# A change to a kernel

A Trainium2 kernel in Tile for eight cores. Each change is traced through the code before it is run; then its result is given, and at the end why.

## The inputs

From the reference program:

~~~python
D_MODEL = 2048
BATCH = 1
SEQ = 256
DEPTH = 2
N_MEM = 256
NUM_MIXERS = 2
N_A = (DEPTH + 1) // 2
N_B = DEPTH // 2
MIX_WIDTH = (3 * D_MODEL) // 4
XA_HEADS = 4
XA_WIDTH = D_MODEL - MIX_WIDTH
XA_DIM = XA_WIDTH // XA_HEADS
HGRN_HEAD_DIM = 128
HGRN_HEADS = MIX_WIDTH // HGRN_HEAD_DIM
GLA_HEADS = 4
GLA_KEY_WIDTH = MIX_WIDTH // 2
GLA_DK = GLA_KEY_WIDTH // GLA_HEADS
GLA_DV = MIX_WIDTH // GLA_HEADS
GLA_GATE_RANK = 16
GLA_GATE_NORMALIZER = 16.0
CHUNK = 64
D_FF = ((8 * D_MODEL // 3 + 255) // 256) * 256
EPS = 1e-6
HGRN_IN = 4 * MIX_WIDTH + XA_WIDTH
GLA_IN = 2 * GLA_KEY_WIDTH + 2 * MIX_WIDTH + GLA_GATE_RANK + XA_WIDTH
kernel_name = "hgrn2_gla_interleaved_memxattn_trunk"
_drawn_inputs = setup_float32
def setup_float32(seed: int = 0) -> dict:
    key = jax.random.key(0)
    ks = jax.random.split(key, 20)
    f32 = jnp.float32
    def nrm(k, shape, scale):
        return jax.random.normal(k, shape, f32) * scale
    def gain(k, shape):
        return 1.0 + 0.02 * jax.random.normal(k, shape, f32)
    return {
        "x": jax.random.normal(ks[0], (BATCH, SEQ, D_MODEL), f32),
        "mem": jax.random.normal(ks[1], (BATCH, N_MEM, D_MODEL), f32),
        "norm_mix": gain(ks[2], (DEPTH, D_MODEL)),
        "norm_ffn": gain(ks[3], (DEPTH, D_MODEL)),
        "norm_mem": gain(ks[4], (D_MODEL,)),
        "norm_final": gain(ks[5], (D_MODEL,)),
        "hgrn_w_in": nrm(ks[6], (N_A, D_MODEL, HGRN_IN), D_MODEL ** -0.5),
        "hgrn_lb_logits": nrm(ks[7], (N_A, MIX_WIDTH), 0.5),
        "hgrn_onorm": gain(ks[8], (N_A, HGRN_HEAD_DIM)),
        "gla_w_in": nrm(ks[9], (N_B, D_MODEL, GLA_IN), D_MODEL ** -0.5),
        "gla_w_gk": nrm(ks[10], (N_B, GLA_GATE_RANK, GLA_KEY_WIDTH), GLA_GATE_RANK ** -0.5),
        "gla_b_gk": nrm(ks[11], (N_B, GLA_KEY_WIDTH), 0.01),
        "gla_onorm": gain(ks[12], (N_B, GLA_DV)),
        "w_mem_kv": nrm(ks[13], (DEPTH, D_MODEL, 2 * XA_WIDTH), D_MODEL ** -0.5),
        "w_out": nrm(ks[14], (DEPTH, D_MODEL, D_MODEL), D_MODEL ** -0.5),
        "w_gate_up": nrm(ks[15], (DEPTH, D_MODEL, 2 * D_FF), D_MODEL ** -0.5),
        "w_down": nrm(ks[16], (DEPTH, D_FF, D_MODEL), D_FF ** -0.5),
    }
def setup_float32(seed=0):
    import zlib
    import numpy as np
    out = dict(_drawn_inputs(seed))
    spreads = {}
    factors = {'norm_ffn': 2.727,
     'norm_mem': 8.0,
     'norm_final': 7.528,
     'hgrn_onorm': 4.132,
     'gla_b_gk': 25.355,
     'gla_onorm': 40.937}
    for name, (base, spread) in spreads.items():
        noise = np.random.default_rng([zlib.crc32(name.encode()), seed]).standard_normal(out[name].shape)
        drawn = base * np.exp(spread * noise) if base else spread * noise
        out[name] = __import__('jax').numpy.asarray(drawn.astype(out[name].dtype))
    for name, factor in factors.items():
        out[name] = (out[name] * factor).astype(out[name].dtype)
    return out
def setup_inputs():
    return {k: jnp.asarray(v).astype(jnp.bfloat16) for k, v in setup_float32(0).items()}
~~~

## The kernel

This version passes the check below. Parts that the changes do not touch are left out, as marked.

~~~python
import concourse.bass as bass
from concourse import mybir
from concourse.masks import make_identity
BF = mybir.dt.bfloat16
F32 = mybir.dt.float32
ALU = mybir.AluOpType
AF = mybir.ActivationFunctionType
AX = mybir.AxisListType.X
D = 2048
T = 128
KT = 16
MIXW = 1536
FF = 704
EPS = 1e-6
ALL = [list(range(8))]
PIECE = 1024
HOP = 140
class Op:
    def __init__(self, eng, name, fn, args, kw):
        self.eng, self.fn, self.args, self.kw, self.ready = eng, fn, args, kw, None
        if "out" in kw:
            outs, rest = [kw["out"]], list(args)
# ... lines 23 to 47 left out
def span(a):
    name, sz = a.tensor.name, 4 if a.dtype == F32 else 2
    if not isinstance(a.offset, int):
        return name, 0, 1 << 30
    lo = a.offset % a.ap[0][0] if a.ap[0][0] else a.offset
    return name, lo * sz, (lo + sum(st * (n - 1) for st, n in a.ap[1:]) + 1) * sz
class Token:
    count = 0
    def __init__(self):
        Token.count += 1
        self.tensor, self.name = self, f"token{Token.count}"
class Eng:
    def __init__(self, obj, eng):
        self.obj, self.eng = obj, eng
    def __getattr__(self, name):
        fn = getattr(self.obj, name)
        return lambda *a, **k: Op(self.eng, name, fn, a, k)
class Alloc:
    def __init__(self, tag, shape, name, dt=F32, reserve=0):
        self.tag, self.shape, self.name, self.dt, self.reserve = tag, shape, name, dt, reserve
class Sched:
    def __init__(self, psum):
        self.psum, self.live, self.freed = psum, {t: 0 for t in psum}, {t: [0] for t in psum}
        self.tag, self.free_at, self.wr, self.rd, self.ev, self.th, self.n = {}, {}, {}, {}, {}, [], 0
        self.free_at["DMA"], self.now = 1000, 0
        self.depth = 1060 * 1024
        self.cols, self.sent, self.wait = {}, {}, {}
    def load(self, o, n, small):
        t0 = max(self.free_at["DMA"], self.now + 1300)
        t = t0 + n / 333 * (2 if small else 1)
        self.free_at["DMA"] = t
        nm, lo, hi = span(o)
        self.wr.setdefault(nm, []).append((lo, hi, t + 900, "DMA"))
    def fire(self, name):
        self.ev[name] = self.now
    def spawn(self, prio, gen):
        self.n += 1
        th = {"p": prio, "n": self.n, "g": gen, "t": self.now, "x": None}
        self.step(th, None, True)
    def release(self, ap):
        nm = ap.tensor.name
        tag = self.tag.pop(nm)
        self.live[tag] -= 1
        self.freed[tag].append(max([r[2] for r in self.rd.get(nm, [])] + [r[2] for r in self.wr.get(nm, [])] + [0]))
    def step(self, th, val, first=False):
        try:
            x = next(th["g"]) if first else th["g"].send(val)
        except StopIteration:
            if not first:
                self.th.remove(th)
            return
        th["x"] = x
        if first:
            self.th.append(th)
    def ready(self, op, t):
        for nm, lo, hi in op.src:
            for a, b, e, g in self.wr.get(nm, ()):
                if a < hi and lo < b:
                    t = max(t, e + (HOP if g != op.eng else 0))
        for nm, lo, hi in op.outs:
            for rec in (self.wr, self.rd):
                for a, b, e, g in rec.get(nm, ()):
                    if a < hi and lo < b and g != op.eng:
                        t = max(t, e + HOP)
        return t
# ... lines 113 to 147 left out
    def run(self):
        while self.th:
            cand = []
            for th in self.th:
# ... lines 152 to 155 left out
                elif isinstance(x, Alloc):
                    if self.live[x.tag] + x.reserve < self.psum[x.tag][1]:
                        cand.append((th["t"], th, None))
                else:
# ... lines 160 to 169 left out
            elif isinstance(x, Alloc):
                pool, k = self.psum[x.tag]
                ap = pool.tile(x.shape, x.dt, name=x.name, tag=x.tag) if pool else Token()
# ... lines 173 to 190 left out
def input_shard_spec():
    return {}
def kernel(tc, ins, outs):
# ... lines 194 to 204 left out
    with ExitStack() as es:
        cst = es.enter_context(tc.tile_pool(name="cst", bufs=1))
        wp = es.enter_context(tc.tile_pool(name="wp", bufs=1))
        rp = es.enter_context(tc.tile_pool(name="rp", bufs=1))
        ap_ = es.enter_context(tc.tile_pool(name="act", bufs=1))
        pmm = es.enter_context(tc.tile_pool(name="pmm", bufs=5, space=bass.MemoryType.PSUM))
        psm = es.enter_context(tc.tile_pool(name="psm", bufs=3, space=bass.MemoryType.PSUM))
        wdmas = []
        def wdma(o, i):
            n = 2
            for d in o.shape:
                n *= d
            ins_ = nc.sync.dma_start(out=o, in_=i)
            S.load(o, n, i.ap[-1][1] * 2 < 512)
            wdmas.append((ins_, n))
            tot = 0
            for d, z in reversed(wdmas):
                tot += z
                if tot > S.depth and d is not ins_:
                    tc.add_manual_dep(ins_.ins, d.ins.name,
                                      mybir.DependencyInfo(mybir.DependencyClass.Sync, mybir.DependencyReason.DATA),
                                      reason="bounded prefetch queue")
                    break
            return ins_
        def act_t(shape, dt, tag, bufs=1):
            return ap_.tile(shape, dt, name=tag, tag=tag, bufs=bufs)
        WAIT = {'Q00': 1150, 'X10': 2600, 'X00': 700, 'P00': 1650, 'Q01': 1400, 'P10': 2600, 'Q10': 1400, 'P01': 700, 'Q02': 1300, 'KVB0': 2200, 'X01': 2600, 'X11': 2700, 'Q11': 1100, 'P02': 600, 'Q03': 1050, 'P11': 900, 'Q12': 370, 'P03': 370, 'Q04': 370, 'X02': 370, 'X12': 370, 'Q13': 370}
        S = Sched({"mm": (pmm, 5), "sm": (psm, 3), "fx": (None, 2)})
        S.wait = WAIT
        mm = Eng(nc.tensor, "PE").matmul
        tr = Eng(nc.tensor, "PE").transpose
        V, A, G = Eng(nc.vector, "DVE"), Eng(nc.scalar, "ACT"), Eng(nc.gpsimd, "POOL")
        def after(ns, op):
            op.late = ns
            return op
        def bc(ap, axis, n):
            u = ap.unsqueeze(axis)
            s = list(u.shape)
            s[axis] = n
            return u.to_broadcast(s)
        xh = []
        for h in range(2):
            t = wp.tile([128, D], BF, name=f"x{h}", tag=f"gu{h}")
# ... lines 248 to 254 left out
        vec = cst.tile([33, 128], BF, name="vec")
# ... lines 256 to 260 left out
        vec2 = cst.tile([12, 128], BF, name="vec2")
        nc.gpsimd.memset(vec2[:], 0.0)
        xo = cst.tile([128, 2, 256], BF, name="xo")
# ... lines 264 to 272 left out
        idf = cst.tile([128, 128], F32, name="idf")
        make_identity(nc, idf[:])
        idb = cst.tile([128, 128], BF, name="idb")
        nc.vector.tensor_copy(idb[:], idf[:])
        onf = cst.tile([128, 128], F32, name="onf")
        nc.gpsimd.memset(onf[:], 1.0)
        onb = cst.tile([128, 128], BF, name="onb")
        nc.gpsimd.memset(onb[:], 1.0)
        epst = cst.tile([128, 1], F32, name="epst")
        nc.gpsimd.memset(epst[:], EPS)
        one1 = cst.tile([128, 1], F32, name="one1")
        nc.gpsimd.memset(one1[:], 1.0)
        reg = cst.tile([128, 8], BF, name="reg")
        nc.gpsimd.memset(reg[:], 0.0)
        reg2 = cst.tile([128, 1], BF, name="reg2")
        nc.vector.tensor_copy(reg2[:], reg[:, bass.ds(par, 1)])
        regp = psm.tile([128, 512], F32, name="regp", tag="sm")
        nc.tensor.matmul(regp[0:8, 0:1], lhsT=reg[:], rhs=reg[:, bass.ds(part, 1)], start=True, stop=True)
        S.warm = lambda o, first: nc.tensor.matmul(o, lhsT=idb[:, 0:o.shape[0]], rhs=onb[:], start=first, stop=first,
                                                   skip_group_check=not first)
        msk = cst.tile([128, 128], F32, name="msk")
# ... lines 294 to 297 left out
        def W(o, i):
            op = Op("SP", "load", wdma, (o, i), {})
            op.src, op.outs, op.cost = [], [], 0
            op.ready = S.free_at["DMA"] - 3200
            return op
        def now(gen):
            try:
                while True:
                    op = next(gen)
                    op.fn(*op.args)
                    if len(wdmas) > 12 and small:
                        o_, i_ = small.pop()
                        nc.sync.dma_start(out=o_, in_=i_)
                        S.load(o_, 40000, False)
            except StopIteration as e:
                return e.value
        def load_win(key, tag, col, width, src, splits=2):
            parts = []
            n = KT // splits
            for s in range(splits):
                t = wp.tile([128, n, width], BF, name=f"{key}_{s}", tag=tag[s] if isinstance(tag, tuple) else f"{tag}_{s}")
                m = min(n, PIECE // width)
                for q in range(0, n, m):
                    q1 = min(q + m, n)
                    yield W(t[:, q:q1], src[(s * n + q) * 128:(s * n + q1) * 128, col].rearrange("(k p) c -> p k c", p=128))
                parts.append(t)
            f = lambda k, lo, hi: parts[k // n][:, k % n, lo:hi]
            f.parts = parts
            return f
        hin = ins["hgrn_w_in"][0]
        c0 = nc.sync.snap(pid * 128 + head * 128)
        def load_w0(nm, off):
            w0[nm] = now(load_win("w0" + nm, "win" + nm, bass.ds(c0 + off, 256), 256, hin))
        load_w0("f", MIXW)
        load_w0("q", 0)
        load_w0("i", 2 * MIXW)
        memr = wp.tile([64, D], BF, name="memr", tag="gu2")
        pair = nc.sync.snap(pid // 4)
        for c_ in range(2):
            cs = slice(c_ * 1024, c_ * 1024 + 1024)
            wdma(memr[:, cs], ins["mem"][0, bass.ds((pid % 4) * 64, 64), cs])
        wk0 = wp.tile([128, KT, 256], BF, name="wk0", tag="dn1")
        memT = wp.tile([128, KT, 64], BF, name="memT", tag="dnx")
        memf = wp.tile([128, KT, 64], F32, name="memf", tag="gu7")
        mscr = wp.tile([64, D], BF, name="mscr", tag="gu3")
        memL = wp.tile([128, KT, 64], BF, name="memL", tag="gu4")
        def load_mat(o, src, col):
            for k0 in range(0, KT, 4):
                yield W(o[:, k0:k0 + 4], src[k0 * 128:(k0 + 4) * 128, col].rearrange("(k p) c -> p k c", p=128))
        wk, wv = [lambda k, lo: wk0[:, k, lo:lo + 128]], []
        def load_kv(l):
            kv = ins["w_mem_kv"][l]
            if l == 0:
                yield from load_mat(wk0, kv, bass.ds(pair * 256, 256))
            else:
                f = yield from load_win("wk1", "winf", bass.ds(pair * 256, 256), 256, kv)
                wk.append(lambda k, lo: f(k, lo, lo + 128))
            g = yield from load_win(f"wv{l}", ("gu5", "gu6") if l == 0 else "winq", bass.ds(pair * 256 + 512, 256), 256, kv)
            wv.append(lambda k, lo: g(k, lo, lo + 128))
        now(load_kv(0))
        w0["x"] = now(load_win("w0x", "winx", bass.ds(head * 128 + 4 * MIXW, 128), 128, hin))
        load_w0("g", 3 * MIXW)
        vc = cst.tile([128, 33], F32, name="vc")
        vc2 = cst.tile([128, 12], F32, name="vc2")
        def vecs():
            ps = yield Alloc("sm", [128, 512], "pvec")
            pv_ = ps.bitcast(BF)[:, 0:33]
            yield tr(pv_, vec[:], idb[0:33, 0:33])
            yield V.tensor_copy(vc[:], pv_)
            S.release(ps)
            S.fire("vc")
        def rs_from_tok(ss_tok, tag, bufs=2, rt=None, n=128, late=0):
            lt = act_t([128, 1], F32, tag + "l")
            yield A.activation(lt[0:n], ss_tok, AF.Ln, bias=epst[0:n], scale=1.0 / D)
            if rt is None:
                rt = act_t([128, 1], F32, tag + "r", bufs)[0:n]
            yield A.activation(rt, lt[0:n], AF.Exp, scale=-0.5)
            dg = act_t([128, 128], F32, "dg", 2)
            yield V.tensor_scalar_mul(dg[0:n, 0:n], idf[0:n, 0:n], rt)
            pb = yield Alloc("sm", [128, 128], "prs")
            yield after(late, mm(pb[:, 0:n], lhsT=onf[0:n, :], rhs=dg[0:n, 0:n], start=True, stop=True))
            rb = act_t([128, n], F32, tag + "b", bufs)
            yield V.tensor_copy(rb[:], pb[:, 0:n])
            S.release(pb)
            return rt, rb
        def gain_T(src, col, hi, lo, done, pr):
            n = [0]
            def low(ps0, ps, g):
                tf = act_t([128, 8, T], F32, "asrc", 2)
                ks = slice(g * 8, g * 8 + 8)
                for k in range(8):
                    yield A.activation(tf[:, k], ps[:, k], AF.Copy, scale=vc[:, col + g * 8 + k:col + g * 8 + k + 1])
                S.release(ps0)
                yield G.tensor_tensor(lo[:, ks, :], tf[:], hi[:, ks, :], ALU.subtract)
                n[0] += 1
                if n[0] == 2:
                    S.fire(done + "lo")
# ... lines 395 to 405 left out
        rt0t = cst.tile([128, 2], F32, name="rt0t")
        xT2 = wp.tile([128, 2, KT, T], BF, name="xT2", tag="dn0")
        xL2 = wp.tile([128, 2, KT, T], BF, name="xL2", tag="wo")
        def xrs(h):
            ss = act_t([128, 1], F32, f"ssx{h}")
            yield A.activation(xL2[:, h].rearrange("p k t -> p (k t)"), xh[h][:], AF.Square, accum_out=ss[:])
            S.fire(f"xsq{h}")
            rt0[h], rb0[h] = yield from rs_from_tok(ss[:], f"rs{h}", rt=rt0t[:, h:h + 1])
            S.fire(f"rs0{h}")
        def xprep(h):
            xT[h] = xT2[:, h]
            yield f"xsq{h}"
            yield from gain_T(xh[h], 0, xT[h], xL2[:, h], f"xT{h}", 12)
# ... lines 419 to 436 left out
        P_, Q_, X_ = [], [], []
        for h in range(2):
            P_.append(rp.tile([128, 8, 2, T], BF, name=f"P{h}"))
            Q_.append(rp.tile([128, 8, 258], BF, name=f"Q{h}"))
            X_.append(rp.tile([128, 8, T], BF, name=f"X{h}"))
        KVB = rp.tile([128, 8, 2, 128], BF, name="KVB")
        cc = es.enter_context(tc.collective(replica_groups=ALL, sems=23, shared_outs=[t[:] for t in P_ + Q_ + X_ + [KVB]]))
        sems = list(cc.sems)
        def send(dst, src, repeat=None, rearrange=None):
            s = sems.pop(0)
            op = Op("POOL", "send", lambda d, x: cc.remote_dma_broadcast_einops(d, x, remote_sem=s, repeat=repeat,
                                                                                 rearrange=rearrange), (dst, src), {})
            n = 2 * 128 * 8 if repeat else 2 * 128
            for d in src.shape[1:]:
                n *= d
            op.outs, op.cost, op.send, op.dur = [], 60, span(dst), n / 360
            inc = yield op
            return s, inc, dst
        def recv(tk):
            op = Op("POOL", "recv", lambda d: cc.wait_inc(tk[0], tk[1], acquire=[d]), (tk[2],), {})
            op.src, op.cost = list(op.outs), 60
            yield op
# ... lines 459 to 462 left out
        V0t = act_t([128, 2, 128], BF, "kvm")
        km = act_t([128, 258], BF, "km")
        nc.gpsimd.memset(km[:, 256:258], 0.0)
        mrs = [None, None]
        def mem_rs():
            yield "xT1"
            ss = act_t([128, 1], F32, "ssm")
            yield A.activation(mscr[:], memr[:], AF.Square, accum_out=ss[0:64])
            mrs[:] = yield from rs_from_tok(ss[0:64], "rm", 1, n=64)
            S.fire("mrs")
        def mem_prep():
            yield "vc"
            yield "xT1"
            ps0 = yield Alloc("mm", [128, 512], "mT")
            ps = ps0.bitcast(BF).rearrange("p (k t) -> p k t", t=64)
            for k in range(KT):
                yield tr(ps[:, k, :], memr[:, k * 128:(k + 1) * 128], idb[0:64, 0:64])
            S.fire("memr")
            yield V.tensor_tensor(memf[:], ps, bc(vc[:, 16:32], 2, 64), ALU.mult)
            S.release(ps0)
            yield A.copy(memT[:], memf[:])
            S.fire("memT")
            yield V.tensor_tensor(memL[:], memf[:], memT[:], ALU.subtract)
            S.fire("memTlo")
        def mem_kv(l):
            mt = memT
            if l == 1:
                yield "xq0"
                yield "kvw0"
                mt = wp.tile([128, KT, 64], BF, name="memT1", tag="winx_0")
                yield G.tensor_copy(mt[:], memT[:])
                S.fire("memT1")
            yield "memT" if l == 0 else "wkv1"
            kp = yield Alloc("mm", [128, 2, 64], f"kp{l}")
            vp = yield Alloc("mm", [128, 2, 64], f"vp{l}")
            def prod(ps, w, m, first, last):
                for u in range(2):
                    for k in range(KT):
                        yield after(2500 if l == 1 and first and u == k == 0 else 0, mm(ps[:, u], lhsT=w(k, u * 128), rhs=m[:, k, :], start=first and u == 0 and k == 0,
                                 stop=last and k == KT - 1, skip_group_check=True))
            yield from prod(kp, wk[l], mt, True, l == 1)
            if l == 0:
                yield from prod(vp, wv[l], memT, True, True)
                yield "memTlo"
                yield from prod(kp, wk[l], memL, False, True)
                S.fire("kvw0")
            yield "mrs"
            rb2 = bc(mrs[1][:], 1, 2)
            two = lambda ap: ap.rearrange("p (u t) -> p u t", u=2)
            if l == 0:
                kf = act_t([128, 128], F32, "htmp")
                yield V.tensor_tensor(two(kf[:]), kp[:], rb2, ALU.mult)
                yield V.tensor_copy(km[:, 0:128], kf[:])
                yield V.tensor_tensor(km[:, 128:256], kf[:], km[:, 0:128], ALU.subtract)
                S.release(kp)
                tkk = yield from send(Q_[0][:], km[:], repeat="R p f -> S p R f")
                vm = act_t([128, 128], BF, "vm")
                yield V.tensor_tensor(two(vm[:]), vp[:], rb2, ALU.mult)
                S.release(vp)
                tkv = yield from send(X_[1][:], vm[:], repeat="R p f -> S p R f")
                tks = [tkk, tkv]
            else:
                kvm = act_t([128, 2, 128], BF, "kvm")
                yield V.tensor_tensor(two(kvm[:, 0]), kp[:], rb2, ALU.mult)
                S.release(kp)
                yield from prod(vp, wv[l], mt, True, True)
                S.fire("kvw1")
                yield V.tensor_tensor(two(kvm[:, 1]), vp[:], rb2, ALU.mult)
                S.release(vp)
                tks = [(yield from send(KVB[:], kvm[:], repeat="R p a f -> S p R a f"))]
            S.fire(f"kvs{l}")
            yield from recv(tks[0])
            quart = lambda ap: ap.rearrange("p (q c) -> p q c", c=64)
            vf = act_t([128, 2, T], BF, "xPT", 1)[:].rearrange("p m t -> p (m t)")
            if l == 0:
                src = lambda o: Q_[0][:, bass.ds(pairv, 4), bass.ds(subv + o, 64)]
                yield V.tensor_tensor(quart(KT0[:]), src(0), src(128), ALU.add)
                S.fire("kv0")
                yield from recv(tks[1])
                yield V.tensor_copy(quart(vf), X_[1][:, bass.ds(pairv, 4), bass.ds(subv, 64)])
            else:
                kvb = KVB[:].rearrange("p r a f -> p r (a f)")
                src = lambda o: kvb[:, bass.ds(pairv, 4), bass.ds(subv + o, 64)]
                yield V.tensor_copy(quart(KT1[:]), src(0))
                S.fire("kv1")
                yield V.tensor_copy(quart(vf), src(128))
            p0 = yield Alloc("sm", [128, 512], "pvT")
            pv_ = p0.bitcast(BF)[:, 0:256].rearrange("p (m d) -> p m d", m=2)
            for m in range(2):
                yield tr(pv_[:, m], vf[:, m * 128:m * 128 + 128], idb[:])
            if l == 0:
                yield V.tensor_copy(V0t[:], pv_)
            else:
                yield V.tensor_copy(Vt1[:, :, 64:128], pv_[:, :, bass.ds(par * 64, 64)])
            S.release(p0)
            S.fire(f"vt{l}")
        def xatt(l, qT, rt, K, vl, lo, dst):
            yield f"kv{l}"
            sc = yield Alloc("sm", [128, 256], "xsc")
            yield mm(sc[:], lhsT=qT[:], rhs=K[:], start=True, stop=True)
            s1 = act_t([128, 1], F32, "xsc1", 2)
            yield V.tensor_scalar_mul(s1[:], rt, 128.0 ** -0.5)
            mx = act_t([128, 1], F32, "xmx", 2)
# ... lines 566 to 580 left out
            PT = act_t([128, 2, T], BF, "xPT", 1)
# ... lines 582 to 589 left out
        def refs(c, nsub):
            return c[:].rearrange("p e (i s) -> p e i s", s=T // nsub)[:, :, :, T // nsub // 2 - 1]
        def decay_k(c, kk, np_, ne, nsub, scl):
            r = refs(c, nsub)
            ks = act_t([np_, ne, nsub, T], BF, "gks")
            for e in range(ne):
                dk = act_t([np_, nsub, T], F32, "gdk")
                for i in range(nsub):
                    yield V.tensor_scalar(dk[:, i], c[:, e], r[:, e, i:i + 1], 60.0 / scl, ALU.subtract, ALU.min)
                yield A.activation(dk[:], dk[:], AF.Exp, scale=scl)
                yield V.tensor_tensor(ks[:, e], dk[:], bc(kk[:, e], 1, nsub), ALU.mult)
            return ks
        def decay_q(c, np_, ne, nsub, scl):
            L = T // nsub
            dq = act_t([np_, ne, T], F32, "gdq")
            yield V.tensor_tensor(dq[:].rearrange("p e (i s) -> p e i s", s=L),
                                  c[:].rearrange("p e (i s) -> p e i s", s=L), bc(refs(c, nsub), 3, L), ALU.subtract)
            yield A.activation(dq[:], dq[:], AF.Exp, scale=-scl)
            return dq
        def decay_state_k(c, kk, np_, ne, scl):
            ncl = act_t([np_, ne], F32, "gncl")
            yield V.tensor_scalar_mul(ncl[:], c[:, :, T - 1], -scl)
            ed = act_t([np_, ne, T], F32, "ged")
            for e in range(ne):
                yield A.activation(ed[:, e], c[:, e], AF.Exp, scale=scl, bias=ncl[:, e:e + 1])
            kd = act_t([np_, ne, T], BF, "gkd")
            yield V.tensor_tensor(kd[:], ed[:], kk[:], ALU.mult)
            return kd
        def decay_inter_q(c, qs, np_, ne, scl):
            ei = act_t([np_, ne, T], F32, "ged")
            yield A.activation(ei[:], c[:], AF.Exp, scale=-scl)
            qi = act_t([np_, ne, T], BF, "gqi")
            yield V.tensor_tensor(qi[:], qs[:], ei[:], ALU.mult)
            return qi
        def softplus_neg(xc, n):
            yield A.activation(xc, xc, AF.Exp, scale=-1.0)
            yield A.activation(xc, xc, AF.Ln, bias=one1[0:n, :])
        def silu_parts(x, xc):
            yield from softplus_neg(xc[:], 128)
            yield A.activation(xc[:], xc[:], AF.Exp, scale=-1.0)
        def clamp_x(ps, rb, n, tag):
            xs = act_t([128, n, T], F32, tag + "x", 2)
            yield V.tensor_tensor(xs[:], ps, bc(rb[:], 1, n), ALU.mult)
            xc = act_t([128, n, T], F32, tag + "c", BUFC.get(tag, 2))
            yield V.tensor_scalar_max(xc[:], xs[:], -40.0)
            return xs, xc
        BUFC = {}
        S0, S1 = [None], [None]
        pr0 = [{}, {}]
        def in0(h):
            for nm in ("f", "q", "i", "g"):
                yield f"xT{h}"
                ps = yield Alloc("mm", [128, 2, T], f"{nm}{h}", reserve=1)
                if nm == "i":
                    pf = ps[:].rearrange("p a t -> p (a t)")
# ... lines 645 to 684 left out
        def gate0(h):
            yield f"g0{h}"
            if h == 1:
                yield "hgrn00"
            xg, sg = pr0[h]["g"]
            yield from silu_parts(xg, sg)
            gg = act_t([128, 2, T], F32, "gg")
            yield V.scalar_tensor_tensor(gg[:], xg[:], vc[:, 32:33], sg[:], ALU.mult, ALU.mult)
            pr0[h]["gg"] = gg
            S.fire(f"gg0{h}")
        def qsilu0(h):
            yield f"q0{h}"
            xq, sq_ = pr0[h]["q"]
            yield from silu_parts(xq, sq_)
            yield V.tensor_tensor(xq[:], xq[:], sq_[:], ALU.mult)
            pr0[h]["qs"] = xq
            S.fire(f"qs0{h}")
        def hgrn(h, ysend):
# ... lines 703 to 705 left out
            P = pr0[h]
# ... lines 707 to 731 left out
            AT = act_t([128, 2, T], BF, "AT")
# ... lines 733 to 759 left out
            yield A.activation(rr[:], rr[:], AF.Exp, scale=-0.5)
            yield V.tensor_tensor(ysend[:], osb[:], rr[:], ALU.mult)
            S.fire(f"hgrn0{h}")
            if h == 1:
                yield "hsf00"
            tky[h] = yield from send(P_[h][:], ysend[:], repeat="R p a t -> S p R a t")
            S.fire(f"y0{h}")
        def xatt0():
            yield "xT0lo"
            yield "xT1lo"
            ps = yield Alloc("mm", [128, T], "X0q", reserve=1)
            xTd = xT2[:].rearrange("p h k t -> p (h k t)")[:, bass.ds(part * (KT * T), KT * T)]
            xLd = xL2[:].rearrange("p h k t -> p (h k t)")[:, bass.ds(part * (KT * T), KT * T)]
            for k in range(KT):
                ks = slice(k * T, k * T + T)
                yield mm(ps[:], lhsT=w0["x"](k, 0, 128), rhs=xTd[:, ks], start=k == 0, stop=False)
                yield mm(ps[:], lhsT=w0["x"](k, 0, 128), rhs=xLd[:, ks], start=False, stop=k == KT - 1)
            S.fire("xq0")
            qT = act_t([128, T], F32, "xq0T")
            yield A.copy(qT[:], ps[:])
            S.release(ps)
            yield "rs00"
            yield "rs01"
            yield from xatt(0, qT, rt0t[:, bass.ds(par, 1)], KT0,
                            lambda m: V0t[:, m, :], 0, xsd[:])
            tkx[0] = yield from send(X_[0][:], xsd[:], repeat="R p f -> S p R f")
            S.fire("xs0")
        pr1 = [{}, {}]
        def in1(h):
            yield "w1"
            yield f"hr10{h}"
            w, hT = w1, st[h]["hT"]
            P = pr1[h]
            def tile(ps, nm, lo, hi):
                for k in range(KT):
                    yield mm(ps, lhsT=w[nm](k, lo, hi), rhs=hT(k), start=k == 0, stop=k == KT - 1)
            Gp = yield Alloc("mm", [128, 2, T], f"G1{h}", reserve=1)
            P["g"] = Gp
            yield from tile(Gp[:, 1, :], "g", 128, 256)
            S.fire(f"gk1{h}")
            X = yield Alloc("mm", [128, T], f"X1{h}", reserve=1)
            yield from tile(X[:], "x", 0, 128)
            S.spawn(3 + h, evac1(h, "x", X))
            for nm in ("k", "q"):
                ps = yield Alloc("mm", [96, 2, T], f"{nm}1{h}", reserve=1)
                for e in range(2):
                    yield from tile(ps[:, e, :], nm, e * 96, e * 96 + 96)
                S.spawn(3 + h, evac1(h, nm, ps))
            Vp = yield Alloc("mm", [128, 384], f"Vp{h}", reserve=1)
            for k in range(KT):
                yield mm(Vp[:], lhsT=hT(k), rhs=w["v"](k, 0, 384), start=k == 0, stop=k == KT - 1)
            S.spawn(3 + h, evac1(h, "v", Vp))
            yield from tile(Gp[:, 0, :], "g", 0, 128)
            S.spawn(3 + h, evac1(h, "g", Gp))
        def evac1(h, nm, ps):
            yield f"rs10{h}"
            P, rb, rt = pr1[h], st[h]["rb"], st[h]["rt"]
            if nm == "k":
                P["kk"] = t = act_t([96, 2, T], F32, "kk", 2)
                yield V.tensor_tensor(t[:], ps[:], bc(rb[0:96, :], 1, 2), ALU.mult)
            elif nm == "q":
                P["qs"] = t = act_t([96, 2, T], F32, "qx", 2)
                yield V.scalar_tensor_tensor(t[:], ps[:], 192.0 ** -0.5, bc(rb[0:96, :], 1, 2), ALU.mult, ALU.mult)
            elif nm == "v":
                vs = act_t([128, 384], BF, "v1s")
                yield A.activation(vs[:], ps[:], AF.Copy, scale=rt)
                S.release(ps)
                ps = None
                P["v"] = v = act_t([128, 384], BF, "v", 2)
                yield V.tensor_copy(v[:, 0:192], vs[:, bass.ds(par * 192, 192)])
                yield V.tensor_copy(v[:, 192:384], vs[:, bass.ds((1 - par) * 192, 192)])
            elif nm == "g":
                yield f"glow{h}"
                P["gx"] = yield from clamp_x(ps[:], rb, 2, "g")
            else:
                P["xqT"] = t = act_t([128, T], BF, "xqT", 2)
                yield A.copy(t[:], ps[:])
            if ps is not None:
                S.release(ps)
            S.fire(f"{nm}e1{h}")
        def gate1(h):
            yield f"ge1{h}"
            if h == 1:
                yield "gla10"
            P = pr1[h]
            xs, sg = P["gx"]
            yield from silu_parts(xs, sg)
            gg = act_t([128, 2, T], F32, "gg")
            for e in range(2):
                yield V.scalar_tensor_tensor(gg[:, e], xs[:, e], vc2[:, 10 + e:11 + e], sg[:, e], ALU.mult, ALU.mult)
            P["gg"] = gg
            S.fire(f"gg1{h}")
# ... lines 852 to 867 left out
        def gla(h, ysend):
# ... lines 869 to 904 left out
            AT = act_t([128, 2, T], BF, "AT")[:, 0]
# ... lines 906 to 937 left out
        def xatt1(h):
            yield f"xe1{h}"
            if h == 1:
                yield "xatt10"
            yield from xatt(1, pr1[h]["xqT"], st[h]["rt"], KT1, lambda m: Vt1[:, m, :], 64, ys[h][64:128, 1, :])
            S.fire(f"xatt1{h}")
            yield f"gla1{h}"
            tky[h] = yield from send(P_[h][:], ys[h][:], repeat="R p a t -> S p R a t")
            S.fire(f"y1{h}")
        st = [{}, {}]
        def put_ss(msg, p):
            yield V.tensor_copy(msg[:, 256:257], p)
            yield V.tensor_tensor(msg[:, 257:258], p, msg[:, 256:257], ALU.subtract)
# ... lines 951 to 970 left out
        def load_out0():
            w = ins["w_out"][0]
            t = wp.tile([128, 16, 256], BF, name="wo0", tag="wo")
            for k0 in range(0, 16, 4):
                yield W(t[:, k0:k0 + 4], w[k0 * 128:(k0 + 4) * 128, own].rearrange("(k p) c -> p k c", p=128))
            return t
# ... lines 977 to 1008 left out
        def load_out1():
            w = ins["w_out"][1]
            yr = w[0:1536, own].rearrange("(r q) c -> q r c", q=192)
            t = wp.tile([128, 2, 8, 256], BF, name="wo1", tag="wo")
            for r0 in (0, 4):
                rs_ = slice(r0, r0 + 4)
                yield W(t[:, 0, rs_], yr[0:128, rs_])
                yield W(t[0:64, 1, rs_], yr[128:192, rs_])
                yield W(t[64:128, 1, rs_], w[1536 + r0 * 64:1536 + (r0 + 4) * 64, own].rearrange("(r p) c -> p r c", p=64))
            return t
# ... lines 1019 to 1034 left out
        def load_gu(l, free=()):
# ... lines 1036 to 1038 left out
            for s in range(8):
# ... lines 1040 to 1042 left out
                t = wp.tile([128, 2, 2 * FF], BF, name=f"gu{l}_{s}", tag=f"gu{s}")
# ... lines 1044 to 1050 left out
        at2 = [cst.tile([128, 2, T], BF, name=f"at2_{h}") for h in range(2)]
# ... lines 1052 to 1054 left out
        def load_dnx0():
            nonlocal dnx
            dnx = wp.tile([128, D], BF, name="dnx", tag="dnx")
            nc.gpsimd.memset(dnx[64:128, :], 0.0)
            yield W(dnx[0:64, :], ins["w_down"][0][bass.ds(pid * FF + 640, 64), :])
            S.fire("wdn0")
        def load_dn(l):
            w = ins["w_down"][l]
            tl = []
            for s in range(4):
                if s % 2 == 0:
                    tt = wp.tile([128, 2, 5, 512], BF, name=f"dn{l}_{s}", tag=f"dn{s // 2}")
                t = tt[:, s % 2]
                cs = slice(s * 512, s * 512 + 512)
                for k0, k1 in (((0, 3), (3, 5)), ((0, 2), (2, 4), (4, 5)))[l]:
                    yield W(t[:, k0:k1], w[bass.ds(pid * FF + k0 * 128, (k1 - k0) * 128), cs]
                            .rearrange("(k p) c -> p k c", p=128))
                tl.append(t)
            wdn[l] = tl
            if l == 1:
                yield W(dnx[0:64, :], w[bass.ds(pid * FF + 640, 64), :])
                S.fire("wdn1")
        BANKS = [[0, 128, 768, 896], [256, 384, 1024, 1152], [512, 640, 1280]]
        def gu(l, h):
# ... lines 1079 to 1084 left out
            def one(b, k):
                for j, lo in enumerate(BANKS[b]):
                    yield mm(bk[b][:, j, :], lhsT=w(k, lo), rhs=hT(k),
                             start=k == 0 and j == 0, stop=k == KT - 1, skip_group_check=True)
            if by_k:
                for b in range(3):
                    bk[b] = yield Alloc("mm", [128, 4, T], f"gu{h}{b}", reserve=1)
                for k in range(12):
                    yield f"wgu{l}{k // 2}"
# ... lines 1094 to 1100 left out
            else:
                for b in range(3):
                    bk[b] = yield Alloc("mm", [128, 4, T], f"gu{h}{b}", reserve=1)
                    for k in range(KT):
                        yield f"wgu{l}{k // 2}"
# ... lines 1106 to 1128 left out
        def dn(l, h):
            yield f"wdn{l}"
            yield f"at0{l}{h}"
            yield f"at1{l}{h}" if h == 0 else f"gue{l}{h}"
            w, at = wdn[l], st[h]["at"]
            src = act_t([128, 8, 2, T], BF, "asrc", 2)
            left = [4]
            ps = [None] * 4
            last = h == 1
            def part(s, k0, k1):
                for k in range(k0, k1):
                    for j in range(4):
                        col = s * 512 + j * 128
                        if last:
                            col = (s % 2) * 1024 + j * 256 + (s // 2) * 128
                        lh = w[col // 512][:, k, col % 512:col % 512 + 128] if k < 5 else dnx[:, col:col + 128]
                        yield mm(ps[s][:, j], lhsT=lh, rhs=at[k // 2][:, k % 2, :], start=k == 0 and j == 0, stop=k == 5,
                                 skip_group_check=True)
            def copy(s):
                if last:
                    dst = src[:].rearrange("p s a t -> p (s a) t")[:, s * 4:s * 4 + 4]
                else:
                    dst = src[:, 2 * s:2 * s + 2].rearrange("p s a t -> p (s a) t")
                yield (A.copy(dst, ps[s][:]) if s % 2 == 0 else V.tensor_copy(dst, ps[s][:]))
                S.release(ps[s])
                left[0] -= 1
                if last and left[0] == 2:
                    S.fire(f"dnc_a{l}")
                if left[0] == 0:
                    S.fire(f"dnc{l}{h}")
            early = 2 if h == 0 else 4
            for s in range(early):
                ps[s] = yield Alloc("mm", [128, 4, T], f"dn{h}{s}", reserve=1)
                yield from part(s, 0, 2 if h else 4)
            if last:
                S.spawn(2, reduce_last(l, src))
            if h:
                yield f"at1{l}{h}"
                for s in range(early):
                    yield from part(s, 2, 4)
            yield f"at2{l}{h}"
            for s in range(4):
                if s < early:
                    yield from part(s, 4, 6)
                else:
                    ps[s] = yield Alloc("mm", [128, 4, T], f"dn{h}{s}", reserve=1)
                    yield from part(s, 0, 6)
                S.spawn(2, copy(s))
            S.fire(f"dn{l}{h}")
            if not last:
                yield f"dnc{l}{h}"
                S.spawn(2 + h if l == 0 else 20, reduce(l, h, src))
        def reduce_last(l, src):
            yield f"dnc_a{l}"
            sv = src[:].rearrange("p s a t -> p (s a) t")
            tks, hn = [], hres[1]
            tks.append((yield from send(X_[0][:], sv[:, 0:8], rearrange="R p S t -> S p R t")))
            yield f"dnc{l}1"
            tks.append((yield from send(X_[1][:], sv[:, 8:16], rearrange="R p S t -> S p R t")))
            for a in range(2):
                yield from recv(tks[a])
                ps = yield Alloc("mm", [128, T], f"rd{a}")
                for r in range(8):
                    yield after(1000 if l == r == 0 else 0,
                                mm(ps[:], lhsT=idb[:], rhs=X_[a][:, r], start=r == 0, stop=r == 7))
                ht = act_t([128, 2, T], F32, "htmp")
                yield V.tensor_tensor(ht[:, 0], ps[:], st[1]["rb"][:], ALU.mult)
                S.release(ps)
                yield V.tensor_tensor(hn[:, a], ht[:, 0], hn[:, a], ALU.add)
            if l == 0:
                yield from h_exchange(1, hn, 2, "10")
            else:
                yield from final(1, hn)
        def reduce(l, h, src):
            tk = yield from send(P_[h][:], src[:], rearrange="R p S a t -> S p R a t")
            yield from recv(tk)
            ht = act_t([128, 2, T], F32, "htmp")
            yield V.reduce_sum(ht[:].rearrange("p a t -> p (a t)"), P_[h][:].rearrange("p r a t -> p (a t) r"), axis=AX)
            yield V.tensor_tensor(ht[:], ht[:], bc(st[h]["rb"][:], 1, 2), ALU.mult)
            hn = hres[h]
            yield V.tensor_tensor(hn[:], ht[:], hn[:], ALU.add)
            if l == 0:
                yield from h_exchange(h, hn, 2, "10")
            else:
                yield from final(h, hn)
        def final(h, hn):
# ... lines 1215 to 1229 left out
            lt_ = act_t([128, 1], F32, f"flt{h}")
            yield A.activation(lt_[:], ss[:], AF.Ln, bias=epst[:], scale=1.0 / D)
            rt = act_t([128, 1], F32, f"frt{h}")
            yield A.activation(rt[:], lt_[:], AF.Exp, scale=-0.5)
            fo = wp.tile([128, 8, 256], BF, name=f"fo{h}", tag=f"gu{h}")
            yield V.tensor_scalar_mul(fo[:, 0:4], Q_[h][:, 0:4, 0:256], rt[:])
            yield V.tensor_scalar_mul(fo[:, 4:8], Q_[h][:, 4:8, 0:256], rt[:])
            for c in range(2):
                nc.sync.dma_start(out=out[0, h * T:(h + 1) * T, c * 1024:c * 1024 + 1024],
                                  in_=fo[:, c * 4:c * 4 + 4].rearrange("p r c -> p (r c)"))
        ys = [act_t([128, 2, T], BF, f"ys{h}") for h in range(2)]
        xsd = act_t([128, T], BF, "xsd")
        gl = cst.tile([128, T], BF, name="gl")
        nc.gpsimd.memset(gl[:], 0.0)
        wgk = cst.tile([128, 192], BF, name="wgk")
        nc.gpsimd.memset(wgk[:], 0.0)
        dgain = cst.tile([128, 2, 128], F32, name="dgain")
        tkx, tky = [None, None], [None, None]
        wgu, wdn = {}, {}
        w1 = {}
        wo0 = wo1 = None
        def loader():
            nonlocal wo0, wo1
            yield "xT1lo"
            yield from load_gu(0, ((2, "memr"), (3, "wo0"), (4, "kvw0")))
            yield "in01"
            yield from load_dn(0)
            yield "memT1"
            yield from load_dnx0()
            yield from load_kv(1)
            S.fire("wkv1")
            gin = ins["gla_w_in"][0]
            wdma(wgk[64:80, :], ins["gla_w_gk"][0, :, bass.ds(head * 192, 192)])
            w1["g"] = yield from load_win("w1g", "wing", bass.ds(pid * 192 + 3072, 256), 256, gin)
            for j_, p_ in enumerate(w1["g"].parts):
                yield W(p_[:, :, 192:208], gin[j_ * 1024:(j_ + 1) * 1024, 4608:4624].rearrange("(k p) c -> p k c", p=128))
            w1["k"] = yield from load_win("w1k", "winf", bass.ds(head * 192 + 768, 256), 256, gin)
            w1["q"] = yield from load_win("w1q", "winq", bass.ds(head * 192, 256), 256, gin)
            w1["v"] = yield from load_win("w1v", "wini", bass.ds(head * 384 + 1536, 384), 384, gin)
            yield "kvw1"
            w1["x"] = yield from load_win("w1x", "winx", bass.ds(head * 128 + 4624, 128), 128, gin)
            S.fire("w1")
            yield "out01"
            wo1 = yield from load_out1()
            S.fire("wo1")
            yield "gue01"
            yield from load_gu(1)
            yield "dn01"
            yield from load_dn(1)
        def load_wo0():
            nonlocal wo0
            yield "xq0"
            wo0 = yield from load_out0()
            S.fire("wo0")
        S.spawn(0, load_wo0())
        S.spawn(0, loader())
        S.spawn(0, vecs())
        for h in range(2):
            S.spawn(1, xrs(h))
            S.spawn(1 + h, xprep(h))
            S.spawn(20 + h, in0(h))
            S.spawn(5 + 3 * h, hgrn(h, ys[h]))
            S.spawn(5.2 + 3 * h, qsilu0(h))
            S.spawn(5.4 + 3 * h, gate0(h))
            S.spawn(3 + h, out0(h))
            S.spawn(6 + h, xatt1(h))
            S.spawn(5 + h, gla(h, ys[h]))
            S.spawn(7 + h, gate1(h))
            S.spawn(3 + h, out1(h))
            S.spawn(30 + h, in1(h))
            for l in range(2):
                S.spawn(24 + 2 * h, gu(l, h))
                S.spawn(23 + 2 * h, dn(l, h))
        S.spawn(2.5, xatt0())
        S.spawn(14, late())
# ... lines 1305 to 1308 left out
        E = mybir.EngineType
# ... lines 1310 to 1312 left out
~~~

## The check

Each version is built for the chip and then run in the instruction-level simulator with its race detector on. The run must end, and the outputs must be finite and agree with the reference within bounds. A version can fail by a data race, a semaphore race, a deadlock, NaN or inf, wrong values, a read of memory that it has not written, or a refusal by the build. The simulator fills memory that was never written with NaN and refuses most reads of bytes that still belong to an earlier tile. Tile gives a tile its slot at its first write; tiles of one tag take their slots in the order in which the code first writes them, while other ready work may be reordered; a deadlock over slots is found when the kernel is built.

## Change 1, to the kernel above

~~~diff
--- before.py
+++ after.py
@@ -350,9 +350,9 @@
             if l == 0:
                 yield from load_mat(wk0, kv, bass.ds(pair * 256, 256))
             else:
-                f = yield from load_win("wk1", "winf", bass.ds(pair * 256, 256), 256, kv)
+                f = yield from load_win("wk1", ("gu0", "gu1"), bass.ds(pair * 256, 256), 256, kv)
                 wk.append(lambda k, lo: f(k, lo, lo + 128))
-            g = yield from load_win(f"wv{l}", ("gu5", "gu6") if l == 0 else "winq", bass.ds(pair * 256 + 512, 256), 256, kv)
+            g = yield from load_win(f"wv{l}", ("gu5", "gu6") if l == 0 else ("gu2", "gu3"), bass.ds(pair * 256 + 512, 256), 256, kv)
             wv.append(lambda k, lo: g(k, lo, lo + 128))
         now(load_kv(0))
         w0["x"] = now(load_win("w0x", "winx", bass.ds(head * 128 + 4 * MIXW, 128), 128, hin))
@@ -494,7 +494,8 @@
                 S.fire("memT1")
             yield "memT" if l == 0 else "wkv1"
             kp = yield Alloc("mm", [128, 2, 64], f"kp{l}")
-            vp = yield Alloc("mm", [128, 2, 64], f"vp{l}")
+            if l == 0:
+                vp = yield Alloc("mm", [128, 2, 64], "vp0")
             def prod(ps, w, m, first, last):
                 for u in range(2):
                     for k in range(KT):
@@ -525,6 +526,7 @@
                 kvm = act_t([128, 2, 128], BF, "kvm")
                 yield V.tensor_tensor(two(kvm[:, 0]), kp[:], rb2, ALU.mult)
                 S.release(kp)
+                vp = yield Alloc("mm", [128, 2, 64], "vp1")
                 yield from prod(vp, wv[l], mt, True, True)
                 S.fire("kvw1")
                 yield V.tensor_tensor(two(kvm[:, 1]), vp[:], rb2, ALU.mult)
@@ -533,7 +535,8 @@
             S.fire(f"kvs{l}")
             yield from recv(tks[0])
             quart = lambda ap: ap.rearrange("p (q c) -> p q c", c=64)
-            vf = act_t([128, 2, T], BF, "xPT", 1)[:].rearrange("p m t -> p (m t)")
+            vf = act_t([128, 2, T], BF, "xPT", 1)[:].rearrange("p m t -> p (m t)") if l == 0 else \
+                act_t([128, 258], BF, "km")[:, 0:256]
             if l == 0:
                 src = lambda o: Q_[0][:, bass.ds(pairv, 4), bass.ds(subv + o, 64)]
                 yield V.tensor_tensor(quart(KT0[:]), src(0), src(128), ALU.add)
@@ -786,7 +789,7 @@
             S.fire("xs0")
         pr1 = [{}, {}]
         def in1(h):
-            yield "w1"
+            yield "w1g"
             yield f"hr10{h}"
             w, hT = w1, st[h]["hT"]
             P = pr1[h]
@@ -797,20 +800,23 @@
             P["g"] = Gp
             yield from tile(Gp[:, 1, :], "g", 128, 256)
             S.fire(f"gk1{h}")
-            X = yield Alloc("mm", [128, T], f"X1{h}", reserve=1)
-            yield from tile(X[:], "x", 0, 128)
-            S.spawn(3 + h, evac1(h, "x", X))
             for nm in ("k", "q"):
+                yield "w1" + nm
                 ps = yield Alloc("mm", [96, 2, T], f"{nm}1{h}", reserve=1)
                 for e in range(2):
                     yield from tile(ps[:, e, :], nm, e * 96, e * 96 + 96)
                 S.spawn(3 + h, evac1(h, nm, ps))
+            yield "w1v"
             Vp = yield Alloc("mm", [128, 384], f"Vp{h}", reserve=1)
             for k in range(KT):
                 yield mm(Vp[:], lhsT=hT(k), rhs=w["v"](k, 0, 384), start=k == 0, stop=k == KT - 1)
             S.spawn(3 + h, evac1(h, "v", Vp))
             yield from tile(Gp[:, 0, :], "g", 0, 128)
             S.spawn(3 + h, evac1(h, "g", Gp))
+            yield "w1x"
+            X = yield Alloc("mm", [128, T], f"X1{h}", reserve=1)
+            yield from tile(X[:], "x", 0, 128)
+            S.spawn(3 + h, evac1(h, "x", X))
         def evac1(h, nm, ps):
             yield f"rs10{h}"
             P, rb, rt = pr1[h], st[h]["rb"], st[h]["rt"]
@@ -1158,7 +1164,7 @@
                     S.fire(f"dnc{l}{h}")
             early = 2 if h == 0 else 4
             for s in range(early):
-                ps[s] = yield Alloc("mm", [128, 4, T], f"dn{h}{s}", reserve=1)
+                ps[s] = yield Alloc("mm", [128, 4, T], f"dn{h}{s}")
                 yield from part(s, 0, 2 if h else 4)
             if last:
                 S.spawn(2, reduce_last(l, src))
@@ -1171,7 +1177,7 @@
                 if s < early:
                     yield from part(s, 4, 6)
                 else:
-                    ps[s] = yield Alloc("mm", [128, 4, T], f"dn{h}{s}", reserve=1)
+                    ps[s] = yield Alloc("mm", [128, 4, T], f"dn{h}{s}")
                     yield from part(s, 0, 6)
                 S.spawn(2, copy(s))
             S.fire(f"dn{l}{h}")
@@ -1256,19 +1262,24 @@
             yield from load_dn(0)
             yield "memT1"
             yield from load_dnx0()
-            yield from load_kv(1)
-            S.fire("wkv1")
             gin = ins["gla_w_in"][0]
             wdma(wgk[64:80, :], ins["gla_w_gk"][0, :, bass.ds(head * 192, 192)])
             w1["g"] = yield from load_win("w1g", "wing", bass.ds(pid * 192 + 3072, 256), 256, gin)
             for j_, p_ in enumerate(w1["g"].parts):
                 yield W(p_[:, :, 192:208], gin[j_ * 1024:(j_ + 1) * 1024, 4608:4624].rearrange("(k p) c -> p k c", p=128))
+            S.fire("w1g")
             w1["k"] = yield from load_win("w1k", "winf", bass.ds(head * 192 + 768, 256), 256, gin)
+            S.fire("w1k")
             w1["q"] = yield from load_win("w1q", "winq", bass.ds(head * 192, 256), 256, gin)
+            S.fire("w1q")
             w1["v"] = yield from load_win("w1v", "wini", bass.ds(head * 384 + 1536, 384), 384, gin)
+            S.fire("w1v")
+            yield "gue01"
+            yield from load_kv(1)
+            S.fire("wkv1")
             yield "kvw1"
             w1["x"] = yield from load_win("w1x", "winx", bass.ds(head * 128 + 4624, 128), 128, gin)
-            S.fire("w1")
+            S.fire("w1x")
             yield "out01"
             wo1 = yield from load_out1()
             S.fire("wo1")
~~~

### Trace

1. The hunks in order.
 - `load_kv`: for l=1, `wk1` moves from tag `winf` to `("gu0", "gu1")` and `wv1` from `winq` to `("gu2", "gu3")`.
 - `mem_kv`: for l=1, `vp1` is taken from PSUM tag `mm` after `kp1` is released.
 - `vf` for l=1 moves from act tag `xPT` to act tag `km`, shape [128, 258] sliced to 256.
 - `in1`: the single event `w1` becomes `w1g`, `w1k`, `w1q`, `w1v`, `w1x`, and the X block moves to the end.
 - `dn`: two `Alloc`s lose `reserve=1`.
 - `loader`: `load_kv(1)` moves behind the g, k, q, v loads and a new `yield "gue01"`; five fires replace `S.fire("w1")`.

2. Space and shape of the moved weights. `load_win` with splits=2 makes [128, 8, 256] BF tiles, 4096 B per partition. The gu tags already hold `x0` (4096 B) and `gu{l}_{s}` of [128, 2, 1408], 5632 B. No slot grows. `tag[s] if isinstance(tag, tuple)` gives gu0 and gu1 for s=0, 1, then gu2 and gu3. `f(k, lo, lo+128)` indexes parts[k//8][:, k%8], which is right for k=0, 7, 8 and 15.

3. Tile order on gu0 is `x0`, `gu0_0`, `wk1_0`, `gu1_0`, `fo0`. Could `wk1_0` be written in the code before a read of `gu0_0`? The new `yield "gue01"` stands before `load_kv(1)`. That event's fire is in partly left out `gu`, but the printed loader uses the same event as the gate directly before `load_gu(1)`, which overwrites the same eight tags, and `dn` for h=1 waits on it as the end of gu. So it marks the last layer-0 gu reads.
 The other end: `gu1_0` must follow the last read of `wk1` and `wv1`. The loader yields "kvw1" before `w1x`, `wo1` and `load_gu(1)`, and `S.fire("kvw1")` follows `yield from prod(vp, wv[l], mt, True, True)`. Both products are emitted by then. The same holds for gu2 and gu3 (`memr`, `mscr` are older still).

4. Tags `winf` and `winq` now go `w0f` → `w1k` and `w0q` → `w1q`. The loader has passed "in01" before either, the same gate that let `wk1` overwrite `w0f`. `winx_0` holds `memT1`; `w1x` still comes after "kvw1", so the last read of `mt` precedes it.

5. Does the loader wait in a circle? It waits on gue01, then kvw1. gu(0,1) needs `wgu0*`, loaded first in the same loader, and `out0`, whose `wo0` has its own thread. No layer-0 gu input comes from `load_kv(1)`. `mem_kv(1)` waits on xq0, kvw0, `wkv1` and mrs; all are fired from layer 0 or by the loader before it blocks on kvw1. On the SP queue the wk1 DMA waits for PE matmuls whose weights were queued earlier on SP, so the queue has no cycle either. `bounded prefetch queue` dependencies point only backwards.

6. Events in `in1`. "w1g" fires after the 16 gate columns (192:208) are loaded over `parts`, so `Gp[:, 1]` finds both pieces; those DMAs overwrite columns of the earlier load, as tracked writes of one tile. `"w1" + nm` gives w1k and w1q, both fired; w1v and w1x are fired too. `w1["x"]` is assigned before `S.fire("w1x")`. Could something else still wait on plain "w1"? No printed line does; left out lines 852 to 867 and `late` cannot be inspected for it.

7. PSUM groups. `Gp[:, 1]` starts and stops before k, q and V; later `Gp[:, 0]` begins with start=True in the same bank. The Trainium skill's PSUM page states that `first_mm` clears bits over the whole bank, not data, so the finished half survives. `vp1` sits alone in its slot; its u=0, k=0 matmul has start, and u=1 finds clear bits and overwrites. `kp1` for l=1 gets stop at k=15 through `l == 1`. Both are closed groups.

8. Does the slot count still make progress? The rule is `self.live[x.tag] + x.reserve < 5`. Before, `dn` could reach only 4 live; now it can reach 5. dn(0,1) first waits on gue01, so all three gu(0,1) banks are already allocated. It takes four and then waits on at1 and at2. Those come from evacuation of gu banks in partly left out code; `BANKS` gives three banks and the at tiles cover them, with no visible allocation needed.
 First trip: dn(0,0) holds 2 (s=0, 1), gu(0,1) up to 2 more with its reserve; dn(0,0) receives at2, copies s=0 and 1, and releases. Middle: s=2 and 3 are allocated one at a time with copies releasing. Last: dn(0,1) holds 4 and another thread 1.

9. Who could hold the fifth while dn needs it? in1(0) keeps Gp until glow0; its k, q and V banks leave at `evac1`, gated by rs100. If dn holds 3 and Gp is 1, the fifth goes either to dn, which then finishes and frees four, or to a short user such as `kp1`, which then frees one. `kp1` waits only on mrs, fired long before; after its release, `vp1` asks for one bank while holding none. So the move removes a hold-and-wait. Nothing that dn needs depends on kvw1 or w1x. At in1(0) waiting on "w1x", Gp and any of the k, q and V banks not yet evacuated can still be held, and their evacuation does not need X. No cycle appears.

10. `vf` for l=1: tag `km`, one buffer. The old tile's last use is the `send(Q_[0][:], km[:], ...)` in mem_kv(0). "kvw0" fires before that send; could the new tile be written first? `wkv1` now lies behind gue01, which needs out0, which needs xatt0 (`kv0`, `V0t`), fired after that send is emitted and received. So the new tile comes later, and its first write waits for the send's read.
 `quart(vf)` splits 256 into 4×64 and writes all of 0:256; columns 256:258 are never read. The transposes take `vf[:, 0:128]` and `vf[:, 128:256]`, bf16 into a bf16 view of an `sm` bank, and the slice is an access pattern. Operands are legal.
 Both branches of the conditional give a [128, 256] view. `kvm` replaces `V0t` in tag `kvm` after xatt0 by the same argument.

11. Cross-core traffic. The KVB exchange moves later. KVB is written once by `send(KVB[:], ...)` and read after `recv(tks[0])`. Did the early exchange order another buffer's reuse? X_[1] (vm) is read before `V0t`, before the xs0 send, before the other cores' out0 and reduce_last(0). Q_[0] is read into KT0 before xs0 likewise. P_[0] is read in `reduce` before h_exchange, which in1, gla and the y1 send depend on. None runs through KVB. The send count is unchanged, so 23 semaphores suffice; each wait follows its own send in one program shared by all cores, so POOL cannot stall crosswise.

12. xatt1(0) waits on "xe10" and "kv1". Now X is last, but "xe1" is fired by evac1 "x", gated only by rs10. y1 is still sent after both xatt1 and gla1, so `ys[h]` is full. gla0 does not wait on X in the printed lines; its body is left out.

13. Weighing: the riskiest new access is the load of `wk1`/`wv1` into gu0 to gu3 between two gu layers. It is closed by `yield "gue01"` in front and `yield "kvw1"` behind. The second risk is bank exhaustion by `dn`, closed by dn's own progress. A remaining doubt is a hidden waiter on "w1" or hidden bank holding. The forecast is that the version passes.

Verdict before the run: it passes the check (chance of passing: 85 in 100).

### Result

The version passed the check.

## Why change 1 passed

A near version deadlocked:

~~~text
concourse.bass_interp.DeadlockException: Deadlock detected!
Tile xPT_2162 (needed by I-2412, InstTensorCopy from kernel.py::145) is waiting for a slot of tag 'xPT' (without tag= or offset=, a tile's tag is its name) of pool 'act' (bufs=1); all of that tag's slots are held by xPT_2349.
If the tiles on a line above must be live at the same time, raise bufs= for their tag or give some of them another tag.
Core 0, ins I-2421, InstTensorScalarPtr from kernel.py::145 deadlocked waiting for instruction I-2412, InstTensorCopy from kernel.py::145 to start in instruction I-2421
[cut]
~~~

From that version to this one:

~~~diff
--- before.py
+++ after.py
@@ -536,5 +536,6 @@
             yield from recv(tks[0])
             quart = lambda ap: ap.rearrange("p (q c) -> p q c", c=64)
-            vf = act_t([128, 2, T], BF, "xPT", 1)[:].rearrange("p m t -> p (m t)")
+            vf = act_t([128, 2, T], BF, "xPT", 1)[:].rearrange("p m t -> p (m t)") if l == 0 else \
+                act_t([128, 258], BF, "km")[:, 0:256]
             if l == 0:
                 src = lambda o: Q_[0][:, bass.ds(pairv, 4), bass.ds(subv + o, 64)]
~~~

The place most likely to break was the reuse of the single-buffer tag `xPT`. After the change `mem_kv(1)` runs behind `yield "gue01"`, late enough to mix with `xatt(1, ...)`, which allocates `PT = act_t([128, 2, T], BF, "xPT", 1)`. Tile hands out the slots of one tag in the order of first writes in the code.

With `vf` for l=1 still on `xPT`, the near version's build stopped: `xPT_2162 (needed by I-2412, InstTensorCopy ...)` waits for a slot, and `all of that tag's slots are held by xPT_2349`. The copy I-2412 is likely `quart(vf)` being filled and xPT_2349 likely the `PT` of `xatt`. `S.fire("kv1")` comes between `quart(KT1[:])` and that fill, so `xatt(1, ...)` can run on and take `xPT` first. Its product needs `Vt1[:, :, 64:128]`, which `mem_kv(1)` writes only after transposing `vf`. Each tile then needs the other: a cycle.

`act_t([128, 258], BF, "km")[:, 0:256]` takes `vf` off that tag. The `km` tag's only other printed tile is the l=0 one, last read by the send into `Q_[0]`, and `xatt0` comes after that read. The rule, slots by first write, is Tile's, and the message confirms it.

On a chip. No chip run of this version is shown, and a pass in the simulator leaves that open.

The trace in hindsight. The forecast was right, but the real risk was not named. Step 10 shows the new `km` slot is free in time and legal, which supports the pass, yet it never asks why `vf` left `xPT`. Step 13 calls the loads into gu0 to gu3 "the riskiest new access"; the near version broke at the `xPT` slot, which step 13 does not weigh. Step 7 says "`vp1` sits alone in its slot"; the tile is indeed alone in its bank, so that holds. Step 11 argues as if the wait in `recv` could stall POOL; `cc.wait_inc` as called here only declares that the count will come, executes nothing and holds no engine, and this core's later accesses of the acquired buffer wait, so `recv` itself cannot stall POOL. The result settles the doubts in steps 6 and 13 about a hidden waiter on `w1` and hidden bank holding. Steps 3, 5, 6, 8, 9, 10, 11 and 12 rest partly on left-out lines, chiefly `gu`, `run`, `out0`, `gla`, `h_exchange` and the `late` part.

To carry over. When a change delays a thread past an event that frees a consumer, list every single-buffer tag both threads use and check that the consumer's tile cannot take the slot while it waits for data the delayed thread still makes through that tag.
